# A change to a kernel

A Trainium2 kernel in raw Bass. Each change is traced through the code before it is run; then its result is given, and at the end why.

## The inputs

From the reference program:

~~~python
D_MODEL = 1024
BATCH = 1
SEQ = 512
DEPTH = 1
D_MIX = D_MODEL
HEAD_DIM = 64
ATTN_WIDTH = D_MIX // 2
CONV_WIDTH = D_MIX - ATTN_WIDTH
N_HEADS = ATTN_WIDTH // HEAD_DIM
N_KV_HEADS = 2
GQA_GROUP = N_HEADS // N_KV_HEADS
KV_WIDTH = N_KV_HEADS * HEAD_DIM
N_CONV_GROUPS = CONV_WIDTH // HEAD_DIM
WINDOW = 128
CONV_K = 3
IN_WIDTH = ATTN_WIDTH + 2 * KV_WIDTH + 3 * CONV_WIDTH
N_KEYS = 128
N_EXPERTS = N_KEYS * N_KEYS
PEER_HEADS = 8
PEER_TOPK = 16
D_KEY = 256
D_HALF = D_KEY // 2
PEER_CHUNK = 128
EPS = 1e-6
NEG = -1e30
DEPTH_2 = 2
N_MIXERS = 2
MLA_HEADS = 8
MLA_Q_LORA = 256
MLA_KV_LORA = 256
MLA_NOPE = 128
MLA_ROPE = 64
MLA_V = 128
ROPE_THETA = 10000.0
Q_BLOCK = 128
HGRN_HEADS = 8
HGRN_DK = D_MODEL // HGRN_HEADS
HGRN_DV = D_MODEL // HGRN_HEADS
HGRN_CHUNK = 64
D_FF = ((8 * D_MODEL // 3 + 255) // 256) * 256
D_PLE = 256
LN_EPS = 1e-5
RMS_EPS = 1e-6
DEEPNORM_ALPHA = (2 * DEPTH_2) ** 0.25
DEEPNORM_BETA = (8 * DEPTH_2) ** -0.25
_drawn_inputs = setup_inputs
def setup_inputs(seed=0):
    out = dict(first_inputs(seed))
    for name, value in second_inputs(seed + 1).items():
        if name != "x":
            out[name + "_2"] = value
    return out
def setup_inputs(seed=0):
    import zlib
    import numpy as np
    out = dict(_drawn_inputs(seed))
    spreads = {}
    factors = {'norm1_g': 3.454,
     'b_in': 3.007,
     'attn_sinks': 8.0,
     'attn_out_g': 5.021,
     'conv_out_g': 5.349,
     'b_out': 4.044,
     'norm2_g': 4.016,
     'final_g': 3.237,
     'mla_q_norm_2': 8.0,
     'mla_kv_norm_2': 8.0,
     'hgrn_lb_logits_2': 8.0,
     'hgrn_out_norm_2': 5.839}
    for name, (base, spread) in spreads.items():
        noise = np.random.default_rng([zlib.crc32(name.encode()), seed]).standard_normal(out[name].shape)
        drawn = base * np.exp(spread * noise) if base else spread * noise
        out[name] = __import__('jax').numpy.asarray(drawn.astype(out[name].dtype))
    for name, factor in factors.items():
        out[name] = (out[name] * factor).astype(out[name].dtype)
    return out
~~~

## The kernel

This version passes the check below. Parts that the changes do not touch are left out, as marked.

~~~python
import numpy as np
import concourse.bass as bass
from concourse import mybir
from contextlib import ExitStack
F32 = mybir.dt.float32
F32R = mybir.dt.float32r
U32 = mybir.dt.uint32
I32 = mybir.dt.int32
ALU = mybir.AluOpType
ACT = mybir.ActivationFunctionType
AX = mybir.AxisListType.X
PLANES = 74
P = 128
T = 512
D = 1024
KC = D // P
TB = T // P
RING = 4
SPLIT = 2
BLOCKS = 8
HEADS = 8
HD = 64
NKEY = 128
# ... lines 24 to 30 stand in the diff
NEG = -1e30
LOWEST = -3e38
CH = 64
NCH = T // CH
LEVELS = 6
PARTS = [("w_in", 19), ("w_out", 8), ("w_query", 16), ("keys", 2), ("up", NKEY), ("down", NKEY)]
# ... lines 37 to 41 left out
FIRST = {}
# ... lines 43 to 46 left out
PRODUCTS = [("w_in", 19), ("w_out", 8), ("w_query", 16), ("keys", 16), ("up", NKEY)]
# ... lines 48 to 50 left out
PROD = {}
_p = 0
for _name, _n in PRODUCTS:
    PROD[_name] = _p
# ... lines 55 to 58 left out
NUMBER = {_name: _i for _i, (_name, _) in enumerate(NORMS)}
# ... lines 60 to 89 left out
def build(nc, stream, ada_w, x_in, params, positions, ple_in, out, gate_map, gelu_map):
    with ExitStack() as ctx:
        def sb(name, shape, dt=F32):
            return ctx.enter_context(nc.sbuf_tensor(name, shape, dt))
        def sem(name):
            return ctx.enter_context(nc.semaphore(name))
        ps = ctx.enter_context(nc.psum_tensor("ps", [P, 8, T], F32))
# ... lines 97 to 99 left out
        X = sb("X", [P, KC, T])
        def overlay(name, first, n, dt):
            with nc.sbuf_tensor(f"{name}_before", [P, first, T], dt) if first else ExitStack():
                with nc.sbuf_tensor(name, [P, n, T], dt) as t:
                    return t
# ... lines 105 to 111 stand in the diff
        ada = sb("ada", [P, 48])
        cs = sb("cs", [P, 8])
        ones = sb("ones", [P, P])
# ... lines 115 to 121 left out
        scan_keep = sb("scan_keep", [P, T])
# ... lines 123 to 137 left out
        bank_free = sem("bank_free")
# ... lines 139 to 175 left out
        gate_exp = sem("gate_exp")
        route_ready = sem("route_ready")
        route_turned = sem("route_turned")
# ... lines 179 to 184 stand in the diff
        ring_loaded = [sem(f"ring_loaded{i}") for i in range(8)]
        gates_loaded = [sem(f"gates_loaded{i}") for i in range(2)]
        mixed_ready = sem("mixed_ready")
# ... lines 188 to 230 left out
            def do(self, ins):
                ins.then_inc(self.sem, 1)
                self.n += 1
                return self.n
            def wait(self, n=None):
                self.eng.wait_ge(self.sem, self.n if n is None else n)
        SHIFT1, SCALE1, GATE1, SHIFT2, SCALE2, GATE2 = range(0, 48, 8)
        def ada_col(part, j=0, n=1):
            return ada[:, part + j:part + j + n]
        ADA_FIRST, ADA_RING, ADA_LAST, ADA_END, ADA_SUMS = 24, 44, 52, 32, (60, 62, 16, 18, 20, 22)
        ADA_HALVES = (2, 3)
        def ada_planes(g):
            first = ADA_FIRST + 8 * g if g < 4 else ADA_RING + 8 * (g % 2) if g < 8 else ADA_LAST if g < 11 else ADA_END
            return A[:, first:first + 8, :].rearrange("p (k a) t -> p k (a t)", a=2)
# ... lines 245 to 248 left out
        def ada_partial(part):
            return A[:, ADA_SUMS[part]:ADA_SUMS[part] + 2, :].rearrange("p a t -> p (a t)")
        def ada_bank(part):
            return ps[:, 3 if part < 2 else 7, 256 + 8 * part:256 + 8 * part + 8]
# ... lines 253 to 257 left out
        zv = A[:, Z:Z + 5, :].rearrange("p a t -> p (a t)")[:, 0:4 * (T + 2)].rearrange("p (c t) -> p c t", c=4)
        STAGE = 16
        SCORES = 48
        GELU = 72
        UR, GR = 16, 24
        gate_ring = A[:, GR:GR + 8, :].rearrange("p (h x) t -> p h (x t)", h=2)\
            .rearrange("p h (b n) -> p h b n", b=TB)
# ... lines 265 to 271 stand in the diff
        TMPO, CENTER, SG, UU, TMPD, TMPG, TMPP, PRAW = 40, 56, 16, 18, 0, 40, 48, 66
        HQ, HLF, HK, HVF, HG, HKH, HKT, HV, HGT, HE, HM, HMASK = 16, 18, 20, 22, 24, 26, 27, 28, 30, 32, 44, 46
        HSTATE, HO, HSQ, HRS = 48, 52, 54, 55
        FORGET, VALUE, OUT_GATE, QUERY = range(4)
        SLOTS = 8
        def two(first, h):
            return plane(first + h % 2)
        def out_gate(h):
            return plane((HGT, HGT + 1, HVF + 1)[h % 3])
        def states(h, c):
            first = HSTATE + 2 * (h % 2) + c // 4
            return A[:, first, c % 4 * P:c % 4 * P + P]
# ... lines 284 to 287 left out
        NORM = {}
# ... lines 289 to 295 left out
        TOTAL, SQUARES = 72, 73
# ... lines 297 to 303 left out
        def blocked_rstd(name):
            at = P if name == "cq" else 0
            return ps[:, 4:8, at:at + P]
# ... lines 307 to 341 left out
        def _(pe):
            mm = nc.tensor.matmul
# ... lines 344 to 346 left out
            def three(out_, left, right, start, stop):
                (lh, ll), (rh, rl) = left, right
                first = mm(out_, lh, rh, start=start, stop=False)
                mm(out_, lh, rl, start=False, stop=False)
                return first, mm(out_, ll, rh, start=False, stop=stop)
            def unsplit(name, ready, operand, k0=0, k1=KC):
                t, p = FIRST[name], PROD[name]
                for k in range(k0, k1):
                    if k == 0:
# ... lines 356 to 358 left out
                        pe.wait_ge(bank_free, p + 1)
# ... lines 360 to 363 left out
            def by_token(tiles, operand, kb, p0, first=lambda j: None):
                pe.wait_ge(bank_free, 2 + p0)
# ... lines 366 to 379 left out
            def linear(name, operand, kb=8, tiles=None, first=0, count=None, mean_of=None, begun=False,
# ... lines 381 to 387 left out
                def some(t0, p0, i, np_, released=False, first=True):
                    for q in range(np_):
# ... lines 390 to 394 left out
                        pe.wait_ge(bank_free, i * per + p + 1)
# ... lines 396 to 408 left out
                if mean_of:
# ... lines 410 to 416 left out
                    mm(ps[:, 4, :], ones[:], X[:, KC - 1, :], start=False, stop=True).then_inc(mean_ready, 1)
                    fill()
                elif loops > 1:
# ... lines 420 to 423 left out
                    if n > loops * per:
                        some(t0 + loops * body, p0 + loops * per, 0, n - loops * per)
                else:
                    some(t0, p0, 0, n)
            def release(last):
                pe.wait_ge(product_ready, last)
                pe.sem_inc(tiles_started, 1)
            def block_sums(name, src, first, last):
                for tb in range(TB):
                    done = mm(ps[:, 2 + NUMBER[name] % 2, 0:P], pick_block[:, 96 - 32 * tb:96 + P - 32 * tb],
                              src[:, tb * P:(tb + 1) * P], start=first and tb == 0, stop=last and tb == TB - 1)
                return done
# ... lines 436 to 450 left out
            def head_sums(i0, i1):
                for i in range(i0, i1):
                    c, j = NSQ["heads"] + i, HEADS_ORDER[i]
                    pe.wait_ge(sq_ready, c + 1)
                    mm(ps[:, 7, :], pick_halves[:, 28 - 4 * j:28 + P - 4 * j], plane(NORM["heads"][0] + c % 4),
                       start=i == 0, stop=i == KC - 1).then_inc(sq_used, 1)
            def spread(j):
# ... lines 458 to 460 left out
                mm(ps[:, 4 + j % 4, :], spread_halves[:, j, :], plane(NORM["heads"][1]), start=True, stop=True)\
                    .then_inc(spread_ready, 1)
            def spread_rstd(name):
                pe.wait_ge(rstd_ready, NUMBER[name] + 1)
                for tb in range(TB):
                    row = slice(32 * tb, 32 * tb + 1)
                    mm(blocked_rstd(name)[:, tb, :], ones[row, :], A[row, NORM[name][1], 0:P], start=True, stop=True)\
                        .then_inc(rstd_spread, 1)
            def ada_columns(part):
                pe.wait_ge(ada_used, 2 * part + 2)
                if part:
                    pe.wait_ge(ada_ready, part)
                for j in range(8):
# ... lines 474 to 480 stand in the diff
            ada_columns(0)
            ada_columns(1)
            spread_rstd("norm1")
# ... lines 484 to 486 left out
            def in_part(g0, g1):
                for g in range(g0, g1):
                    q, k = divmod(g, KC)
                    t, p = FIRST["w_in"] + QKV + q, PROD["w_in"] + QKV + q
                    if k == 0:
                        tile_in(t)
                        pe.wait_ge(bank_free, p + 1)
# ... lines 494 to 500 left out
            def win_scores(u):
# ... lines 502 to 505 left out
                for g in range(4):
                    h = kv * 4 + WIN_ORDER[g]
                    r = slice(64 * (h % 2), 64 * (h % 2) + 64)
                    last = mm(ps[:, 2 + g // 2, (g % 2) * 256 + lo:(g % 2) * 256 + 256],
# ... lines 510 to 513 left out
            pe.wait_ge(bank_free, 2 + PROD["w_in"] + 6)
            win_scores(0)
            pe.wait_ge(bank_free, 2 + PROD["w_in"] + QKV)
            for tb in range(TB):
                r = slice(tb * P, (tb + 1) * P)
                last = nc.tensor.transpose(ps[:, 6, r], A[:, VT, r], ident[:])
            last.then_inc(v_turned, 1)
            for u in range(UNITS):
# ... lines 522 to 548 left out
                for g in range(4):
                    h = WIN_ORDER[g]
                    for kb in kbs:
                        t0 = (n - 1 + kb) * P
                        last = mm(ps[64 * (h % 2):64 * (h % 2) + 64, 6, (h // 2) * P:(h // 2) * P + P],
# ... lines 554 to 557 left out
            release(PROD["w_in"] + 19)
# ... lines 559 to 566 left out
            release(PROD["w_out"] + 8)
# ... lines 568 to 577 left out
            for t in range(2):
                tile_in(FIRST["keys"] + t)
                raw = ring[(FIRST["keys"] + t) % RING]
                for tb in range(TB):
                    for f in range(2):
                        p = PROD["keys"] + t * 8 + tb * 2 + f
                        pe.wait_ge(bank_free, p + 1)
                        if t == 0 and tb == 0:
                            pe.wait_ge(bank_free, 2 + PROD["w_query"] + 16)
                        for j in range(4):
                            hh = t * 8 + f * 4 + j
                            q = A[:, STAGE + hh, tb * P:(tb + 1) * P]
                            last = mm(ps[:, p % 2, j * P:(j + 1) * P], q, raw[:, f * 4 + j, :], start=True, stop=True)
# ... lines 591 to 597 stand in the diff
                    tile_in(FIRST["up"] + t + s, i * 2)
                    pe.wait_ge(bank_free, i * 2 + p + 1)
                wh, wl = (x[(FIRST["up"] + t + s) % SPLIT][:, k, :] for x in (whi, wlo))
                begun, last = three(ps[:, p % 2, :], (wh, wl), (hi("norm2", k), lo("norm2", k)), k == 0, k == KC - 1)
# ... lines 602 to 605 left out
            def expert_up(first, n):
                def pair(i):
                    for s in range(2):
                        for k in range(KC):
                            up_step(first, i, s, k)
                if n == 2:
                    pair(0)
                else:
                    with pe.Fori(0, n // 2) as i:
                        pair(i)
            done = 0
            for tb in range(TB):
                expert_up(done, EARLY[tb])
                done += EARLY[tb]
# ... lines 620 to 623 left out
                expert_up(done, TURNING)
                done += TURNING
                toks = P // AMONG[tb]
                with pe.Fori(0, AMONG[tb] // 2) as i:
                    for s in range(2):
                        for k in range(KC):
                            up_step(done, i, s, k)
# ... lines 631 to 641 stand in the diff
            pe.wait_ge(bank_free, 2 + PROD["up"] + NKEY)
            pe.wait_ge(gate_bank_free, 2 + P)
            pe.wait_ge(route_taken, TB)
# ... lines 645 to 658 left out
            with pe.Fori(0, NKEY // 4 - 2) as i:
# ... lines 660 to 663 left out
            pe.sem_inc(tiles_started, 1)
            sums("final")
            spread_rstd("final")
            def down_product(q):
                t, p = FIRST["dqkv"] + q, PROD["dqkv"] + q
                tile_in(t)
                pe.wait_ge(bank_free, p + 1)
# ... lines 671 to 688 left out
            by_token("uv", "ckv", 2, PROD["uv"],
                     lambda j: pe.wait_ge(scaled_ready, SCALED["cq"] + 2) if j == 4 else None)
            def qk(i):
# ... lines 692 to 695 left out
                if i < 2:
                    pe.wait_ge(bank_free, 2 + PROD["uv"] + p % 2 + 1)
                else:
                    pe.wait_ge(bank_free, p + 1)
# ... lines 700 to 709 left out
            def out_part(name, operand, q, k0, k1, starts):
                t, p = FIRST[name] + q, PROD[name] + q
                for k in range(k0, k1):
                    if k == 0:
                        tile_in(t)
                        pe.wait_ge(bank_free, p + 1)
# ... lines 716 to 724 left out
            def mla_scores(m):
                n, pair = mla_unit(m)
                if m % 4 == 0:
                    pe.wait_ge(bank_free, 2 + PROD["qk"] + PAIR_PRODUCTS * (pair + 1))
                    pe.wait_ge(rope_ready, 2 + pair)
                pe.wait_ge(exp_ready, UNITS + m)
                for g in range(2):
                    h = 2 * pair + g
                    out_ = ps[:, 2 + g, 0:(n + 1) * P]
# ... lines 734 to 772 left out
            def ple_products(i, q0, q1):
                for q in range(q0, q1):
# ... lines 775 to 777 left out
                    pe.wait_ge(bank_free, p + 1)
# ... lines 779 to 797 left out
            def hgrn_part(h, part, k0, k1):
                t, p = FIRST["hgrn"] + 4 * h + part, PROD["hgrn"] + 4 * h + part
                for k in range(k0, k1):
                    if k == 0:
                        tile_in(t)
                        pe.wait_ge(bank_free, p + 1)
# ... lines 804 to 854 left out
            def hgrn_o_part(q, k0, k1):
                t, p = FIRST["hgrn_o"] + q, PROD["hgrn_o"] + q
                for k in range(k0, k1):
                    if k == 0:
                        tile_in(t)
                        pe.wait_ge(bank_free, p + 1)
# ... lines 861 to 873 left out
            for i in range(HEADS + 2):
                a, b, c = i, i - 1, i - 2
                for s in range(SLOTS):
# ... lines 877 to 888 left out
                    if c >= 0:
                        if s == 0:
                            hgrn_out(c)
                        if s == 2:
# ... lines 893 to 895 left out
                            mm(ps[:, 2, :], ones[:], plane(HSQ), start=True, stop=True).then_inc(hsum_ready, 1)
                    if 0 <= b < HEADS:
# ... lines 898 to 902 left out
                        if s == 1:
                            pe.wait_ge(bank_free, 2 + PROD["hgrn"] + 4 * b + VALUE + 1)
# ... lines 905 to 917 left out
        def _(act):
            fn = nc.scalar.activation
            def take(name, j, out_, func=ACT.Copy, **kw):
                p = PROD[name] + j
                act.wait_ge(product_ready, p + 1)
                fn(out_, ps[:, p % 2, :], func, **kw).then_inc(bank_free, 1)
# ... lines 924 to 950 left out
            act.sem_inc(bank_free, 2)
            act.sem_inc(gate_bank_free, 2)
# ... lines 953 to 997 left out
            def win_turned(u):
# ... lines 999 to 1004 left out
                fn(dst, src, ACT.Copy).then_inc(pt_taken, 1)
            def win_out(u):
                kv, n = divmod(u, TB)
                fn(A[:, ATT + 2 * kv:ATT + 2 * kv + 2, n * P:(n + 1) * P],
                   ps[:, 6, 0:2 * P].rearrange("p (c t) -> p c t", c=2), ACT.Copy).then_inc(o_taken, 1)
            def win_values():
                act.wait_ge(v_turned, 1)
                fn(plane(PV), ps[:, 6, :], ACT.Copy).then_inc(v_taken, 1)
# ... lines 1013 to 1015 left out
            def head_squares(i0, i1):
                for i in range(i0, i1):
# ... lines 1018 to 1022 left out
                    fn(plane(NORM["heads"][0] + c % 4), plane(ATT + j) if j < 4 else zv[:, j - 4, 2:T + 2],
# ... lines 1024 to 1058 left out
            for t in range(2):
                for tb in range(TB):
                    for f in range(2):
                        take("keys", t * 8 + tb * 2 + f, plane(SCORES + 4 * tb + 2 * t + f))
            def gelu_one(n0, s, i=0, waits=True):
                n, p = n0 + s, PROD["up"] + n0 + s
                if waits:
                    act.wait_ge(gelu_stored[s], i * 16 + 16 * (n // 2))
                act.wait_ge(product_ready, i * 2 + p + 1)
                fn(plane(GELU + s), ps[:, p % 2, :], ACT.Gelu).then_inc(bank_free, 1)
                act.wait_ge(bank_free, i * 2 + 2 + p + 1)
                act.dma_start(gelu_map[bass.ds(i * 2 + n, 1)].rearrange("i j t -> j i t"),
                              A[:, GELU + s:GELU + s + 1, :]).then_inc(gelu_stored[s], 16)
# ... lines 1072 to 1084 stand in the diff
                    gelu_one(done + k // 2 * 2, k % 2, waits=done + k >= 2)
                    if tb and k < 4:
                        store_gates(tb - 1, k)
                    if k == EXPS[tb]:
                        act.wait_ge(gate_in, tb + 1)
                        g_ap = routed[:, 2, :]
                        fn(g_ap, g_ap, ACT.Exp).then_inc(gate_exp, 1)
# ... lines 1092 to 1115 stand in the diff
                              .rearrange("i j t -> j i t")).then_inc(ring_loaded[m % 8], 16)
                if m % 4 == 0:
                    act.dma_start(gate_ring[:, m // 4 % 2], gate_map[bass.ds(i * 2 + m // 4, 1)]
                                  .rearrange("g j b n -> (g j) b n")).then_inc(gates_loaded[m // 4 % 2], 16)
            def high_mixed(n, i=0, load=True):
# ... lines 1121 to 1123 left out
                fn(hi("mixed", n % 4), plane(UR + n % 8), ACT.Copy).then_inc(mixed_hi, 1)
# ... lines 1125 to 1128 left out
            assert done == last
            for q in range(3):
                gelu_one(last + q // 2 * 2, q % 2)
                store_gates(TB - 1, q)
            gelu_one(last + 2, 1)
            gelu_one(last + 4, 0)
            for q in range(2):
                act.wait_ge(gate_stored[q], 16 * TB)
            for s in range(4):
                load_mixed(s)
            gelu_one(last + 4, 1)
            for s in range(4, 8):
                load_mixed(s)
            gelu_out(last + 6)
            act.wait_ge(gate_stored[2], 16 * TB)
# ... lines 1144 to 1146 left out
            act.wait_ge(gate_stored[3], 16 * TB)
# ... lines 1148 to 1154 left out
            with act.Fori(0, NKEY // 8 - 2) as i:
# ... lines 1156 to 1163 left out
            def latent_ready(j):
                act.wait_ge(bank_free, 2 + PROD["dqkv"] + j + 1)
# ... lines 1166 to 1177 left out
            def take_values(name, at, first):
                for j in range(2 * TB):
                    act.wait_ge(product_ready, PROD[name] + at + j + 1)
                    fn(A[:, first + 4 * (j % 2):first + 4 * (j % 2) + 4, j // 2 * P:j // 2 * P + P],
                       ps[:, j, :].rearrange("p (h e) -> p h e", h=4), ACT.Copy).then_inc(bank_free, 1)
# ... lines 1183 to 1187 left out
            scale = 192 ** -0.5
# ... lines 1189 to 1197 left out
            def mla_turned(m):
                w = (mla_unit(m)[0] + 1) * P
                fn(A[:, MPT[m % 2]:MPT[m % 2] + 2, 0:w], ps[:, 4:6, 0:w], ACT.Copy).then_inc(pt_taken, 1)
            def mla_out(m):
                n, pair = mla_unit(m)
                fn(A[:, OM + 2 * pair:OM + 2 * pair + 2, n * P:(n + 1) * P],
                   ps[:, 6, 0:2 * P].rearrange("p (c t) -> p c t", c=2), ACT.Copy).then_inc(o_taken, 1)
            def high_pair(pair):
                act.wait_ge(o_taken, UNITS + 4 * pair + 4)
                for j in range(2 * pair, 2 * pair + 2):
                    fn(hi("o_mla", j), plane(OM + j), ACT.Copy).then_inc(hi_ready, 1)
# ... lines 1209 to 1230 left out
            def ffn_and_ple(f):
# ... lines 1232 to 1234 left out
                with act.Fori(0, FF // 2) as i:
                    for j in range(2):
                        p = PROD[f"ffn_in{f}"] + 2 * j
                        act.wait_ge(product_ready, i * 4 + p + 1)
                        fn(plane(SG + j), ps[:, p % 2, :], ACT.Silu).then_inc(bank_free, 1)
                        act.wait_ge(product_ready, i * 4 + p + 2)
                        fn(plane(UU + j), ps[:, (p + 1) % 2, :], ACT.Copy).then_inc(bank_free, 1)
# ... lines 1242 to 1253 left out
                for j in range(KC + 1):
                    if j < KC:
                        take(f"ple_gate{f}", j, plane(TMPG + j), ACT.Sigmoid)
                    if f == 0 and j:
                        act.wait_ge(residual_ready, RES["ple0"] + j)
                        fn(hi("x_hgrn", j - 1), X[:, j - 1, :], ACT.Copy).then_inc(hi_ready, 1)
            ffn_and_ple(0)
            for i in range(HEADS + 3):
                a, b, c, d = i, i - 1, i - 2, i - 3
                if 0 <= b < HEADS:
# ... lines 1264 to 1266 left out
                    act.wait_ge(bank_free, 2 + PROD["hgrn"] + 4 * b + OUT_GATE + 1)
# ... lines 1268 to 1271 left out
                    fn(plane(HKT), ps[:, 2, :], ACT.Copy).then_inc(kt_taken, 1)
                if 0 <= c < HEADS:
# ... lines 1274 to 1282 left out
                    act.sem_inc(intra_taken, 1)
                if 0 <= b < HEADS:
# ... lines 1285 to 1287 left out
                    fn(two(HV, b), ps[:, 2, :], ACT.Copy).then_inc(vt_taken, 1)
                if 0 <= d < HEADS:
                    act.wait_ge(gated_ready, d + 1)
                    fn(hi("o_hgrn", d), two(HO, d), ACT.Copy).then_inc(hi_ready, 1)
                if a < HEADS:
# ... lines 1293 to 1298 left out
                    fn(two(HK, a), ps[:, p % 2, :], ACT.Sigmoid, scale=-1.0).then_inc(bank_free, 1)
                if 0 <= c < HEADS:
# ... lines 1301 to 1303 left out
                    fn(plane(HRS), ps[:, 2, :], ACT.Sqrt, scale=1.0 / P, bias=eps_col[1e-6]).then_inc(hroot_ready, 1)
# ... lines 1305 to 1329 left out
        def _(dve):
            v = nc.vector
            own = Steps(dve, dve_step)
            def taken(name, j):
                dve.wait_ge(bank_free, 2 + PROD[name] + j + 1)
# ... lines 1335 to 1372 left out
            dve.sem_inc(ones_ready, 1)
# ... lines 1374 to 1379 left out
            v.tensor_tensor(t2, lb1, t0, ALU.subtract).then_inc(lb_in, 1)
# ... lines 1381 to 1394 left out
            def ada_accumulate(g, k0=0, k1=4):
                part, half = divmod(g, 2)
# ... lines 1397 to 1414 left out
            def ada_take(part):
                dve.wait_ge(ada_sums, part + 1)
                v.tensor_tensor(ada_col(8 * part, 0, 8), ada_bank(part), col("b_ada", 8 * part, 8),
                                ALU.add).then_inc(ada_ready, 1)
            def modulation(part, at, gain):
                dve.wait_ge(ada_ready, at)
# ... lines 1421 to 1466 left out
            def convolve(j):
# ... lines 1468 to 1479 left out
                v.tensor_tensor(zv[:, j, 2:T + 2], cp, plane(PB_ + j), ALU.mult).then_inc(conv_ready, 1)
# ... lines 1481 to 1505 left out
            for j in range(KC):
                taken("w_out", j)
                v.scalar_tensor_tensor(out=X[:, j, :], in0=plane(PQ + j), scalar=ada_col(GATE1, j), in1=X[:, j, :],
                                       op0=ALU.mult, op1=ALU.add).then_inc(residual_ready, 1)
                if 1 <= j < 5:
                    ada_accumulate(11, j - 1, j)
                if 1 <= j < KC - 1:
                    total, first = plane(SQUARES), NORM["norm2"][0]
# ... lines 1514 to 1539 left out
            def top_half(tb, h, k):
                s = scores_of(tb).rearrange("p (h n) -> p h n", h=16)
                if k:
                    own.wait()
                if k == 0:
                    own.do(v.max(best[:, h, 0:8], s[:, h, :]))
                elif k == 1:
                    own.do(v.max_index(best_i[:, h, 0:8], best[:, h, 0:8], s[:, h, :]))
                elif k == 2:
                    own.do(v.match_replace(out=s[:, h, :], in_to_replace=best[:, h, 0:8], in_values=s[:, h, :],
                                           imm_value=LOWEST))
                elif k == 3:
                    own.do(v.max(best[:, h, 8:16], s[:, h, :]))
                else:
                    own.do(v.max_index(best_i[:, h, 8:16], best[:, h, 8:16], s[:, h, :]))
            def top_halves(tb):
                s = scores_of(tb).rearrange("p (h n) -> p h n", h=16)
                taken("keys", 8 + tb * 2 + 1)
# ... lines 1558 to 1565 left out
                                           imm_value=LOWEST))
                own.wait()
                for h in range(16):
                    own.do(v.max(best[:, h, 8:16], s[:, h, :]))
# ... lines 1570 to 1575 stand in the diff
                own.do(v.tensor_copy(best_f, best_i))
                pair = best.rearrange("p (h f) k -> p h f k", f=2)
                cand4 = four.rearrange("p (h a b) -> p h a b", h=8, a=TOPK)
                cand = four.rearrange("p (h n) -> p h n", h=8)
                for h in range(8):
                    own.do(v.tensor_tensor(cand4[:, h], pair[:, h, 0, :].unsqueeze(2).broadcast_to([P, TOPK, TOPK]),
                                           pair[:, h, 1, :].unsqueeze(1).broadcast_to([P, TOPK, TOPK]), ALU.add))
# ... lines 1583 to 1602 left out
                v.tensor_tensor(g_ap, top, top[:, :, 0:1].broadcast_to([P, 8, TOPK]), ALU.subtract)\
# ... lines 1604 to 1614 left out
                for f, place in enumerate((place1, place2)):
                    own.do(v.tensor_tensor(pick3, place.unsqueeze(2).broadcast_to([P, P, TOPK]),
                                           grid[:, 0:TOPK].unsqueeze(1).broadcast_to([P, P, TOPK]), ALU.is_equal))
                    own.wait()
                    own.do(v.tensor_tensor(pick, pick, bf[:, :, f, :].unsqueeze(2).broadcast_to([P, 8, TOPK, TOPK]),
                                           ALU.mult))
                    own.wait()
                    own.do(v.tensor_reduce(routed[:, f, :], pick3, AX, ALU.add))
                    own.wait()
                dve.wait_ge(gate_exp, tb + 1)
                own.do(v.tensor_reduce(total, g_ap, AX, ALU.add))
                own.wait()
                own.do(v.reciprocal(total, total))
# ... lines 1628 to 1647 stand in the diff
            own.wait()
            own.do(v.tensor_scalar(ang, ang, col("inv_freq"), None, ALU.mult))
            own.wait()
            own.do(v.tensor_scalar(k, ang, 1.0 / (2.0 * np.pi), None, ALU.mult))
            own.wait()
            own.do(v.tensor_scalar(k, k, ROUND, None, ALU.add))
            own.wait()
            own.do(v.tensor_scalar(k, k, -ROUND, None, ALU.add))
            own.wait()
            for c in TWO_PI:
                own.do(v.scalar_tensor_tensor(out=ang, in0=k, scalar=-c, in1=ang, op0=ALU.mult, op1=ALU.add))
# ... lines 1659 to 1665 left out
            v.tensor_scalar(plane(COS), k, -1.0, float(np.pi / 2), ALU.mult, ALU.add).then_inc(rope_in, 1)
# ... lines 1667 to 1672 left out
            def low_mixed(n, i=0):
                dve.wait_ge(mixed_hi, i * 8 + n + 1)
                v.tensor_tensor(lo("mixed", n % 4), plane(UR + n % 8), hi("mixed", n % 4).bitcast(F32), ALU.subtract)\
                    .then_inc(mixed_lo, 1)
            mix(0)
            with dve.Fori(0, NKEY // 8 - 1) as i:
# ... lines 1679 to 1685 left out
            for j in range(KC):
                dve.wait_ge(sums_ready, j + 1)
                v.scalar_tensor_tensor(out=X[:, j, :], in0=ps[:, j, :], scalar=ada_col(GATE2, j), in1=X[:, j, :],
                                       op0=ALU.mult, op1=ALU.add).then_inc(residual_ready, 1)
# ... lines 1690 to 1703 left out
            def rope(main, swapped, n):
# ... lines 1705 to 1709 left out
                v.tensor_tensor(a, a, b, ALU.add).then_inc(rope_ready, 1)
# ... lines 1711 to 1716 left out
            scale = 192 ** -0.5
            def mla_shift(m):
# ... lines 1719 to 1725 left out
                v.tensor_scalar(sm(m, 0, 2), sm(m, 0, 2), -scale, None, ALU.mult).then_inc(shift_ready, 1)
# ... lines 1727 to 1747 left out
            def residual(stage, tmp, to):
                total = plane(TOTAL)
                for j in range(KC):
                    taken(stage, j)
                    v.scalar_tensor_tensor(out=X[:, j, :], in0=X[:, j, :], scalar=ALPHA, in1=plane(tmp + j),
                                           op0=ALU.mult, op1=ALU.add).then_inc(residual_ready, 1)
# ... lines 1754 to 1761 left out
            def layer_norm(name, gain, bias):
# ... lines 1763 to 1765 left out
                for j in range(KC):
                    v.scalar_tensor_tensor(out=plane(CENTER + j), in0=ps[:, 4, :], scalar=-1.0 / D, in1=X[:, j, :],
                                           op0=ALU.mult, op1=ALU.add).then_inc(centered_ready, 1)
                for j in (4, 6):
# ... lines 1770 to 1772 left out
                    v.tensor_tensor(total, total, plane(NORM[name][0] + c % 4 + 1), ALU.add).then_inc(squares_added, 1)
# ... lines 1774 to 1779 left out
            def ffn_and_ple(f):
                layer_norm(f"mix{f}", "ln_mix_g", "ln_mix_b")
                ff_hi, ff_lo = parts[f"ff{f}"]
                with dve.Fori(0, FF // 2) as i:
                    for j in range(2):
                        dve.wait_ge(bank_free, i * 4 + 2 + PROD[f"ffn_in{f}"] + 2 * j + 2)
# ... lines 1786 to 1796 left out
                def add_ple(j):
# ... lines 1798 to 1800 left out
                    v.tensor_tensor(X[:, j, :], X[:, j, :], plane(TMPP + j), ALU.add).then_inc(residual_ready, 1)
# ... lines 1802 to 1822 left out
            def to_end(h):
# ... lines 1824 to 1827 left out
                v.tensor_tensor(plane(HKH).rearrange("p (c t) -> p c t", c=NCH),
                                g4[:, :, CH - 1:CH].broadcast_to([P, NCH, CH]), g4, ALU.subtract).then_inc(decay_in, 1)
# ... lines 1830 to 1858 left out
            def update_states(h, c0, c1):
# ... lines 1860 to 1863 left out
                for c in range(c0, c1):
# ... lines 1865 to 1867 left out
                    else:
                        dve.wait_ge(state_ready, (NCH - 1) * h + c)
                        v.scalar_tensor_tensor(out=states(h, c), in0=states(h, c - 1), scalar=dec[:, h, c:c + 1], in1=d,
                                               op0=ALU.mult, op1=ALU.add).then_inc(state_ready, 1)
# ... lines 1872 to 1923 left out
        def _(pool):
# ... lines 1925 to 1946 left out
            def split(slot, n, i=0, held=True):
# ... lines 1948 to 1951 left out
                pool.sem_inc(split_begun, 1)
                g.tensor_scalar(h[:], raw[:], 1.0, 0.0, ALU.mult, ALU.add).then_inc(whi_ready, 1)
                pool.wait_ge(whi_ready, i * RING + n + 1)
                g.tensor_tensor(rest[:], raw[:], h[:].bitcast(F32), ALU.subtract).then_inc(split_ready, 1)
            def loaded(n):
                pool.wait_ge(weights_loaded[n % RING], 16 * (n // RING + 1))
                pool.wait_ge(split_ready, n)
                pool.sem_inc(whi_ready, 1)
                pool.sem_inc(split_ready, 1)
# ... lines 1961 to 1968 left out
            pool.sem_inc(whi_ready, 1)
            pool.sem_inc(split_ready, 1)
# ... lines 1971 to 1982 left out
            pool.sem_inc(consts_ready, 1)
            done = 3
            for name in UNSPLIT[1:]:
# ... lines 1986 to 1991 left out
                done = n + 2
                if name != "hgrn":
                    split((n + 2) % RING, n + 2, held=False)
                    done = n + 3
            def gaps(h, lv):
# ... lines 1997 to 2002 left out
                g.tensor_tensor(xv[:, :, 0, :], mid, gv[:, :, 0, :], ALU.subtract).then_inc(gap_ready, 1)
# ... lines 2004 to 2016 left out
            done = FIRST["hgrn_o"] + 2
            for name in ("ffn_in1", "ple_gate1"):
# ... lines 2019 to 2023 left out
                done = n + 3
            split_tiles(done, NTILES)
        @block.sync
        def _(sp):
# ... lines 2028 to 2055 left out
            def refill_unsplit(name):
                sp.wait_ge(product_ready, PROD[name] + 1)
# ... lines 2058 to 2075 left out
            for t in range(2):
                sp.wait_ge(product_ready, PROD["keys"] + 8 * (t + 1))
                refill(FIRST["keys"] + RING + t)
            done = FIRST["keys"] + RING + 2
            for name in UNSPLIT[3:]:
                refills(done, FIRST[name] + RING)
                refill_unsplit(name)
                done = FIRST[name] + RING + 1
# ... lines 2084 to 2099 left out
def kernel(**inputs):
# ... lines 2101 to 2106 left out
    for j in range(4):
        at = 768 + P * j
# ... lines 2109 to 2112 left out
    keys = np.stack([a["peer_keys1"], a["peer_keys2"]], axis=1)
# ... lines 2114 to 2172 left out
~~~

## The check

Each version is built for the chip and then run in the instruction-level simulator with its race detector on. The run must end, and the outputs must be finite and agree with the reference within bounds. A version can fail by a data race, a semaphore race, a deadlock, NaN or inf, wrong values, a read of memory that it has not written, or a refusal by the build. The simulator fills memory that was never written with NaN and refuses most reads of bytes that still belong to an earlier tile. The race detector takes semaphore waits and drains, with what follows from them, as order. Queue order serves between TensorE's matmuls and transposes, except in the row-tile case below; on another engine it does not order a compute instruction's write after an earlier compute instruction's read, whatever the distance. It also counts as data races, when nothing orders them, two engines on one PSUM bank and 32-partition quadrant, reads included; two matmuls from different row tiles of one tiling mode into one bank and quadrant; and two Pool instructions in which different Q7 cores both read or both write the same 16 partitions, the cores being counted from each operand's start partition. A wait on an engine's compute instruction covers its earlier compute instructions. Most reads of SBUF or PSUM bytes last written under another tensor's name are refused, padding included.

## Change 1, to the kernel above

~~~diff
--- before.py
+++ after.py
@@ -24,7 +24,7 @@
 TOPK = 16
 EARLY = (14, 12, 12, 10)
 TURNING = 2
-EXPS = (11, 5, 5, 5)
+EXPS = (11, 7, 7, 7)
 AMONG = (16, 16, 16, 16)
 FF = 22
 ALPHA = (2 * 2) ** 0.25
@@ -105,7 +105,9 @@
         parts = {name: [overlay(f"{name}_{side}", first, n, F32R) for side, first in zip(("hi", "lo"), PARTS_AT[name])]
                  for name, n in SPLITS + [("mixed", 4)]}
         grid = ps[:, 3, 0:P]
-        hots = overlay("hots", 69, 2, F32)
+        hots = overlay("hots", 69, 2, F32R)
+        weighted = overlay("weighted", 48, 4, F32R)
+        gate_high = overlay("gate_high", 66, 1, F32R)[:, 0, 2 * P:3 * P]
         gated = overlay("gated", HFF, 2, F32)
         A = sb("A", [P, PLANES, T])
         par = sb("par", [P, NCOLS])
@@ -179,6 +181,8 @@
         route_taken = sem("route_taken")
         onehot_ready = sem("onehot_ready")
         onehot_free = sem("onehot_free")
+        same_ready = sem("same_ready")
+        low_ready = sem("low_ready")
         gate_bank_free = sem("gate_bank_free")
         gate_stored = [sem(f"gate_stored{q}") for q in range(4)]
         gelu_stored = [sem(f"gelu_stored{i}") for i in range(2)]
@@ -265,7 +269,12 @@
         accf = A[:, 64:72, :].rearrange("p a t -> p (a t)")
         staging = A[:, STAGE:STAGE + 32, :].rearrange("p a t -> p (a t)").rearrange("p (i t) -> p i t", i=NKEY)
         turned = accf[:, 2048:2048 + 4 * P].rearrange("p (a t) -> p a t", a=4)
-        hot2, hot1 = (hots[:, a, :].rearrange("p (s i) -> p s i", s=4) for a in range(2))
+        hot2 = hots[:, :, :].rearrange("p a (s i) -> p (a s) i", i=P)
+        hot1 = weighted[:, :, :].rearrange("p a (s w i) -> p (a s) w i", w=2, i=P)
+        same = ps[:, 2, :].rearrange("p (s i) -> p s i", s=4)
+        def gate_parts(g):
+            first = 4 + 2 * (g % 2)
+            return ps[:, first:first + 2, :].rearrange("p b (u w i) -> p b u w i", w=2, i=P)
         routed = accf[:, 1664:2048].rearrange("p (a t) -> p a t", a=3)
         DOWN, COS, SIN, ANG, POS, CQN, CKN, QN, QR, QS, KN, VM, OM = 16, 64, 65, 66, 71, 27, 29, 40, 48, 52, 56, 0, 8
         MPROBS, MPT = (16, 18), (68, 70)
@@ -474,7 +483,7 @@
                     last = mm(ada_bank(part)[:, j:j + 1], ada_partial(part)[:, j * P:(j + 1) * P],
                               ones[:, 0:1], start=True, stop=True)
                 last.then_inc(ada_sums, 1)
-            pe.sem_inc(onehot_free, 4)
+            pe.sem_inc(onehot_free, 8)
             pe.sem_inc(tiles_started, 1)
             pe.wait_ge(ones_ready, 1)
             sums("norm1")
@@ -591,7 +600,6 @@
                             if tb == 0 and f == 0 and j == 0:
                                 last.then_inc(tiles_started, 1)
                         last.then_inc(product_ready, 1)
-            ps_gates = ps[:, 6:8, :].rearrange("p b (t i) -> p b t i", t=4)
             def up_step(t, i, s, k):
                 p = PROD["up"] + t + s
                 if k == 0:
@@ -631,11 +639,12 @@
                             for m in range(toks // KC):
                                 at = s * toks + k * toks // KC + m
                                 tok = tb * P + at
-                                pe.wait_ge(onehot_ready, i * (2 * toks) + tok + 1)
                                 if at % 4 == 0:
+                                    pe.wait_ge(onehot_ready, i * (toks // 2) + tok // 4 + 1)
+                                    pe.wait_ge(low_ready, i * (toks // 2) + tok // 4 + 1)
                                     pe.wait_ge(gate_bank_free, i * (toks // 2) + tok // 4 + 1)
-                                out_ = ps_gates[:, at // 4 % 2, at % 4, :]
-                                mm(out_, hot2[:, at % 4, :], hot1[:, at % 4, :], start=True, stop=True)\
+                                out_ = gate_parts(at // 4)[:, at % 4 // 2, at % 2, :, :]
+                                mm(out_, hot2[:, at % 8, :], hot1[:, at % 8, :, :], start=True, stop=True)\
                                     .then_inc(onehot_free, 1)
                 done += AMONG[tb]
             expert_up(done, NKEY - done)
@@ -1072,13 +1081,21 @@
             def gelu_out(n0, i=0, waits=True):
                 for s in range(2):
                     gelu_one(n0, s, i, waits)
+            def weigh(tb, g):
+                act.wait_ge(same_ready, tb * (P // 4) + g + 1)
+                act.wait_ge(onehot_free, tb * P + 4 * g + 4)
+                for part in (3,):
+                    for at in range(4):
+                        tok = 4 * g + at
+                        last = fn(hot1[:, tok % 8, part - 2, :], same[:, at, :], ACT.Copy,
+                                  scale=turned[:, part, tok:tok + 1])
+                last.then_inc(low_ready, 1)
             def store_gates(tb, q):
                 act.wait_ge(gate_bank_free, 2 + 32 * (tb + 1))
                 g = slice(q * NKEY // 16, (q + 1) * NKEY // 16)
                 r = slice(q * NKEY // 4, (q + 1) * NKEY // 4)
                 act.dma_start(gate_map[g, :, tb, :].rearrange("g j n -> j g n"),
                               staging[:, r, :].rearrange("p (g i) t -> p g (i t)", i=4)).then_inc(gate_stored[q], 16)
-            ps_gates = ps[:, 6:8, :].rearrange("p b (t i) -> p b i t", t=4)
             done = 0
             for tb in range(TB):
                 for k in range(EARLY[tb]):
@@ -1092,24 +1109,17 @@
                 done += EARLY[tb]
                 act.wait_ge(route_turned, tb + 1)
                 fn(turned[:, 0:3, :], ps[:, 2, 0:3 * P].rearrange("p (a t) -> p a t", a=3), ACT.Copy).then_inc(route_taken, 1)
-                if tb == 0:
-                    act.wait_ge(bank_free, 2 + PROD["keys"] + 16)
-                else:
-                    for q in range(4):
-                        act.wait_ge(gate_stored[q], 16 * tb)
+                weigh(tb, 0)
+                weigh(tb, 1)
                 gelu_out(done)
                 done += TURNING
-                toks = P // AMONG[tb]
-                with act.Fori(0, AMONG[tb] // 2) as i:
-                    for s in range(2):
-                        for b in range(toks // 4):
-                            at = s * toks + 4 * b
-                            act.wait_ge(onehot_free, i * (2 * toks) + 4 + tb * P + at + 4)
-                            fn(staging[:, :, bass.ds(i * (2 * toks) + at, 4)], ps_gates[:, b % 2, :, :], ACT.Copy)\
-                                .then_inc(gate_bank_free, 1)
-                        gelu_one(done, s, i)
+                for n in range(AMONG[tb]):
+                    for g in (2 * n + 2, 2 * n + 3):
+                        if g < P // 4:
+                            weigh(tb, g)
+                    gelu_one(done + n // 2 * 2, n % 2)
                 done += AMONG[tb]
-            act.wait_ge(onehot_free, 4 + T)
+            act.wait_ge(onehot_free, 8 + T)
             act.dma_start(plane(POS).bitcast(I32), positions).then_inc(pos_loaded, 16)
             def load_mixed(m, i=0):
                 act.dma_start(A[:, UR + m % 8:UR + m % 8 + 1, :], gelu_map[bass.ds(i * 8 + m, 1)]
@@ -1570,6 +1580,11 @@
                 own.wait()
                 for h in range(16):
                     own.do(v.max_index(best_i[:, h, 8:16], best[:, h, 8:16], s[:, h, :]))
+            def add_gates(tb, g):
+                dve.wait_ge(onehot_free, tb * P + 4 * g + 12)
+                halves = gate_parts(g).rearrange("p b u w i -> p w i (b u)")
+                v.tensor_tensor(staging[:, :, 4 * g:4 * g + 4], halves[:, 0], halves[:, 1], ALU.add)\
+                    .then_inc(gate_bank_free, 1)
             def route(tb):
                 four = scores_of(tb)
                 own.wait()
@@ -1628,20 +1643,44 @@
                 own.wait()
                 v.tensor_tensor(g_ap, g_ap, total.unsqueeze(2).broadcast_to([P, 8, TOPK]), ALU.mult)\
                     .then_inc(route_ready, 1)
+            AMONG_HALVES = 52
             top_halves(0)
             for tb in range(TB):
                 route(tb)
                 dve.wait_ge(route_taken, tb + 1)
                 if tb + 1 < TB:
                     taken("keys", 8 + tb * 2 + 3)
-                for tok in range(P):
-                    dve.wait_ge(onehot_free, tb * P + tok + 1)
-                    t = slice(tok, tok + 1)
-                    v.tensor_scalar(hot2[:, tok % 4, :], grid, turned[:, 1, t], None, ALU.is_equal)
-                    v.tensor_scalar(hot1[:, tok % 4, :], grid, turned[:, 0, t], turned[:, 2, t], ALU.is_equal,
-                                    ALU.mult).then_inc(onehot_ready, 1)
-                    if tb + 1 < TB and tok % 8 < 5:
-                        top_half(tb + 1, tok // 8, tok % 8)
+                own.do(v.tensor_copy(gate_high, turned[:, 2, :]))
+                own.wait()
+                own.do(v.tensor_tensor(turned[:, 3, :], turned[:, 2, :], gate_high.bitcast(F32), ALU.subtract))
+                own.wait()
+                rows = grid.unsqueeze(1).broadcast_to([P, 4, P])
+                halves_done = 0
+                for g in range(P // 4):
+                    def column(a):
+                        return turned[:, a, 4 * g:4 * g + 4].unsqueeze(2).broadcast_to([P, 4, P])
+                    at = slice(4 * (g % 2), 4 * (g % 2) + 4)
+                    if tb or g:
+                        dve.wait_ge(low_ready, tb * (P // 4) + g)
+                    v.tensor_tensor(same, rows, column(0), ALU.is_equal).then_inc(same_ready, 1)
+                    while tb + 1 < TB and halves_done < AMONG_HALVES * (g + 1) // (P // 4):
+                        top_half(tb + 1, halves_done // 5, halves_done % 5)
+                        halves_done += 1
+                    dve.wait_ge(onehot_free, tb * P + 4 * g + 4)
+                    v.tensor_tensor(hot2[:, at, :], rows, column(1), ALU.is_equal)
+                    dve.wait_ge(same_ready, tb * (P // 4) + g + 1)
+                    v.tensor_tensor(hot1[:, at, 0, :], same, column(2), ALU.mult).then_inc(onehot_ready, 1)
+                    if g == 0:
+                        dve.wait_ge(bank_free, 2 + PROD["keys"] + 16)
+                        for q in range(4 if tb else 0):
+                            dve.wait_ge(gate_stored[q], 16 * tb)
+                    if g >= 2:
+                        add_gates(tb, g - 2)
+                while tb + 1 < TB and halves_done < 80:
+                    top_half(tb + 1, halves_done // 5, halves_done % 5)
+                    halves_done += 1
+                add_gates(tb, P // 4 - 2)
+                add_gates(tb, P // 4 - 1)
             ang, k, r = plane(ANG), plane(ANG + 1), plane(SIN)
             dve.wait_ge(pos_loaded, 16)
             own.do(v.tensor_copy(ang, plane(POS).bitcast(I32)))
~~~

### Trace

1. Hunks in order.
- `EXPS` becomes (11, 7, 7, 7): the place of ACT's Exp in its early loop.
- `hots` becomes F32R at planes 69-70. `weighted` (F32R, planes 48-51) and `gate_high` (plane 66, columns 256:384) are new overlays.
- Semaphores `same_ready` and `low_ready` are new.
- `hot2` is 8 slots of 128, `hot1` is 8 slots of 2x128, `same` is PSUM bank 2, `gate_parts(g)` is banks 4-5 or 6-7.
- `onehot_free` starts at 8 instead of 4.
- PE waits per group of four tokens on `onehot_ready`, `low_ready` and `gate_bank_free`, and issues matmuls with N=256.
- ACT gains `weigh`, loses the gate copies out of PSUM, and drops its waits on `keys` bank releases and `gate_stored`.
- DVE gains `add_gates`, the split of the gate into high and low, and the grouped one-hot loop.

2. `EXPS`. With `EARLY` (14, 12, 12, 10), k reaches 11 for tb=0 and 7 for the others, so every Exp is still issued. `store_gates(tb - 1, k)` still runs at k<4, before it.

3. Sizes. `hots` is 2x512 = 8x128. `weighted` is 4x512 = 2048 = 8x2x128. A bank of `gate_parts` is u2 x w2 x 128 = 512, so a matmul output of 256 fp32 stays within one bank. For toks = 128/16 = 8 and KC = 8, m is only 0 and at = 8s+k. Slot at%8 is k; pair at//4%2 is 0 for k=0..3 and 1 for k=4..7. The shapes agree.

4. Counts, PE and `gate_bank_free`. Group g waits for g+1 with an initial 2 from ACT, so g-1 additions are complete: groups 0..g-2. Group g-2 is the last user of that pair of banks, so the refill is ordered. `add_gates(tb, g)` waits `onehot_free` at tb*128 + 4g + 12. Less the initial 8 that is 4g+4 matmuls, so group g is complete. For g=31 the wait is 136 = 8+128, the whole block.

5. Could the slots be overwritten early? DVE waits 4g+4, so 4g-4 matmuls are complete, groups 0..g-2, and slot half g%2 was last read by group g-2. ACT's `weigh` uses the same count. The loop at g=31 waits 128, meaning 120 matmuls, groups 0..29. Closed.

6. Can the four engines hold each other? At g=2, DVE needs 12, so group 0 multiplied. PE needs `onehot_ready` 1, `low_ready` 1 and the initial 2. ACT gives `low_ready` 1 and 2 through `weigh(tb, 0)` and `weigh(tb, 1)` before `gelu_out`. In the AMONG loop, n=0 weighs groups 2 and 3; group 3 needs groups 0 and 1, which PE runs in the first up tile without needing that tile's Gelu. At n=15, g = 32 and 33 are skipped. DVE at g=1 waits `low_ready` 1, independent of anything later on DVE. No cycle appears in the printed lines.

7. `weighted` against scores. `SCORES` is 48, with four planes per token block as written by `take("keys", ...)`, so planes 48-51 belong to tb=0. Those are consumed in `route(0)`, before the first `route_ready` and therefore before `route_taken` 1. The readers of `hot1` see bytes written under `weighted`: part 0 by DVE, part 1 by ACT, both awaited by PE. What else lies in plane 66 columns 256:384 is set by left-out lines; `gate_high` is written by DVE and read after `own.wait()`.

8. The split. `gate_high` takes a rounded copy of `turned[:, 2, :]`; `turned[:, 3, :]` takes the rest, waited on before `same`. ACT reads `turned[:, 3, ...]` after `same_ready`, which covers the earlier DVE instructions. The F32R output of the DVE multiplication carries the high part, and the ACT output the low part. The arithmetic is consistent.

9. Bank 2, `same`. Does PE's next route transpose meet a late reader? The transpose lines are left out, but `route(tb+1)` follows `add_gates(tb, 31)`, which waits for all 128 matmuls; these waited for `low_ready` of group 31. If the transposes await `route_ready`, all readers have ended.

10. Within one group, who touches bank 2, and when? Take tb=0, g=0.
- DVE: `v.tensor_tensor(same, rows, column(0), ALU.is_equal).then_inc(same_ready, 1)`, value 1.
- ACT: `act.wait_ge(same_ready, tb * (P // 4) + g + 1)`, value 1; `act.wait_ge(onehot_free, ...)`, value 4 against an initial 8. Then four activations with input `same[:, at, :]`, bank 2, all 128 partitions.
- DVE: waits `onehot_free` 4, writes `hot2`, waits `same_ready` 1, then `v.tensor_tensor(hot1[:, at, 0, :], same, column(2), ALU.mult)`, which reads bank 2 on all 128 partitions.

Is there an order between ACT's reads and DVE's read? DVE's next wait on `low_ready` is at g=1, after this multiplication. ACT waits on no `onehot_ready`. PE waits for both, so it orders neither against the other. The two reads are free to overlap in all four quadrants. The Trainium skill's PSUM page lists ScalarE-read with VectorE-read on one bank and quadrant among the colliding pairs, and the check counts reads. The same holds for a middle group, g=16, and for g=31.

11. Does anything order the next write of `same` behind DVE's own multiplication? At g=1 the wait is `low_ready` 1. That comes from ACT after `same_ready` 1, issued before the multiplication of g=0. The latest `onehot_free` wait, 4, covers no matmul of group 0, and no `own.wait()` stands between the multiplication and the next `same`. Later, `add_gates(tb, g-3)` covers only groups through g-3. So the write for g after the read for g-1, both on DVE, is also unordered under the stated rule that queue order does not serve there.

12. `add_gates` operands: `halves[:, 0], halves[:, 1]` both lie in PSUM. The skill's PSUM page says a VectorE instruction may take at most one tensor input from PSUM, the second being read as zeros without an error. On the chip the low halves would then be lost, leaving a gate error at F32R precision. A builder might refuse this form, but no printed line or page says it does.

13. Other operand checks. `same` and `hot2` take one PSUM input, `rows`, and one SBUF column; `same` is written as fp32. ACT's scale is a [P, 1] column. DVE alone reads bank 3 here among the printed lines. `staging` is written after `gate_stored` waits of 16*tb at g=0, before the first `add_gates` at g=2, and after the `keys` products are taken, so the moved waits are in place.

14. Weighing. The unordered ACT and DVE reads of bank 2 recur in every group from the first, independent of schedule, with the DVE write-after-read on `same` as a second instance. The two-PSUM-input addition is a rival: it could be refused at build, or give slightly wrong values at the end. The skill describes it as silent, so the data race is expected to be met first.

Verdict before the run: it fails with a data race (chance of passing: 4 in 100).

### Result

The version was refused by the build.

~~~text
AssertionError: tensor_tensor: in0 and in1 cannot both be in PSUM; an instruction reads at most one non-scalar input from PSUM (copy one to SBUF first)
  line 2208, in kernel: build(nc, *args, out, gate_map, gelu_map)
  line 1339, in build: @block.vector
  line 1678, in _: add_gates(tb, g - 2)
  line 1586, in add_gates: v.tensor_tensor(staging[:, :, 4 * g:4 * g + 4], halves[:, 0], halves[:, 1], ALU.add)\
~~~

## Trying a fix

Step 12 names this operand pair, and the message refuses it: in `add_gates(tb, g - 2)`, in0 and in1 are `halves[:, 0]` and `halves[:, 1]`, both from `ps`. One reduction over `w` needs only one input. Steps 10 and 11 also hold: ACT must start after DVE's multiplication, so `weigh` should await `onehot_ready`.

~~~diff
--- before.py
+++ after.py
@@ -1083,5 +1083,5 @@
                     gelu_one(n0, s, i, waits)
             def weigh(tb, g):
-                act.wait_ge(same_ready, tb * (P // 4) + g + 1)
+                act.wait_ge(onehot_ready, tb * (P // 4) + g + 1)
                 act.wait_ge(onehot_free, tb * P + 4 * g + 4)
                 for part in (3,):
@@ -1583,6 +1583,6 @@
             def add_gates(tb, g):
                 dve.wait_ge(onehot_free, tb * P + 4 * g + 12)
-                halves = gate_parts(g).rearrange("p b u w i -> p w i (b u)")
-                v.tensor_tensor(staging[:, :, 4 * g:4 * g + 4], halves[:, 0], halves[:, 1], ALU.add)\
+                halves = gate_parts(g).rearrange("p b u w i -> p i (b u) w")
+                v.tensor_reduce(staging[:, :, 4 * g:4 * g + 4], halves, AX, ALU.add)\
                     .then_inc(gate_bank_free, 1)
             def route(tb):
~~~

The reduction takes one PSUM input with 128x4x2 elements per partition and writes 128x4 sums. ACT reads `same` only after `onehot_ready`, and the next DVE write waits for `low_ready`, so both hazards on bank 2 close. DVE's multiplication needs no matching `low_ready`, so the new wait should make no cycle. Remaining risks are the three-dimensional free pattern of the reduction and unseen users of plane 66 or planes 48-51; these keep the forecast moderate. Chance of passing: 70 in 100.

The patched version passed the check.

The run confirms that the reduction builds and the whole version passes; it was not run on a chip. The patch removes the refused operand pair, since `v.tensor_reduce` reads the two halves as one PSUM input, and it keeps the N=256 products and the split gate. It gives up the overlap of ACT's weighing with DVE's `hot2` comparison and multiplication in the same group. The `onehot_ready` wait was never tested alone, so no run proved that the races of steps 10 and 11 would be reported without it.

## Why change 1 failed

The deciding rule is the builder's own limit on one VectorE instruction such as this `tensor_tensor`: at most one non-scalar input from PSUM. The Trainium skill's PSUM page states the same limit. Before the change ACT copied each gate result out of `ps_gates` with one input, and DVE's `tensor_scalar` comparisons took `grid` as their only PSUM tensor. No VectorE instruction replaced by the change combined two PSUM tensors.

On a chip. The build refuses this version, so no program exists and nothing reaches a chip.

The trace in hindsight. Step 12 reached the line and the rule and named a refusal as possible, then set it aside because "no printed line or page says it does". Step 14 then ranked that refusal below the data race because the form is described as silent on the chip, which says nothing of what the build accepts. The check lists refusal by the build, and a refusal comes before any simulated race, so step 14's ranking was backwards: the build traces `add_gates` whatever the schedule, while the overlap of steps 10 and 11 needs a program that runs.

The counts in steps 4 and 5 hold. The unordered reads of `same`, and its next write after DVE's multiplication, were not run in the failing version. The patched version does not have them: the multiplication increments `onehot_ready`, ACT's `weigh` waits on it, and DVE's next write of `same` waits on `low_ready`, which puts the three in a chain.

To carry over. When a change gives one VectorE instruction two tensor inputs, trace both to their memory (a pointer scalar does not count); if both are in PSUM, forecast a build refusal ahead of any race found later in the run.
